# A change to a kernel

A Trainium2 kernel in Tile for eight cores. Each change is traced through the code before it is run; then its result is given, and at the end why.

## The inputs

From the reference program:

~~~python
D_MODEL = 1024
BATCH = 1
SEQ = 512
DEPTH = 2
DEC_BATCH = 1
DEC_SEQ = 256
PAST_LEN = 128
GRID_W = 64
CHUNK = 128
A_WIDTH = D_MODEL // 2
A_GROUPS = 4
A_GROUP_DIM = A_WIDTH // A_GROUPS
NA_HEADS = 8
NA_HEAD_DIM = (D_MODEL - A_WIDTH) // NA_HEADS
NA_WIDTH = NA_HEADS * NA_HEAD_DIM
NA_KH_MAX = 8
NA_KW = 16
DIFF_HEADS = 8
DIFF_HEAD_DIM = D_MODEL // DIFF_HEADS // 2
DIFF_WIDTH = DIFF_HEADS * 2 * DIFF_HEAD_DIM
D_FF = 4 * D_MODEL
Q_BLOCK = 128
LN_EPS = 1e-5
DEEPNORM_ALPHA = (2 * DEPTH) ** 0.25
DEEPNORM_BETA = (8 * DEPTH) ** -0.25
kernel_name = "hybrid_gmlp_natten_diffattn_encoder"
_first_inputs = setup_float32
_narrow_inputs = setup_float32
~~~

The reference program's inputs, by name, type and shape, before any split over the cores:

~~~text
x_prompt: bfloat16 [1, 512, 1024]
x_sample: bfloat16 [1, 256, 1024]
l0_w_in: bfloat16 [1024, 2560]
l0_w_out: bfloat16 [1024, 1024]
l0_gate_ln_g: bfloat16 [512]
l0_gate_ln_b: bfloat16 [512]
l0_w_spatial: bfloat16 [4, 128, 128]
l0_b_spatial: bfloat16 [4, 128]
l0_na_rpb: bfloat16 [8, 15, 31]
l0_ln1_g: bfloat16 [1024]
l0_ln1_b: bfloat16 [1024]
l0_w_ff1: bfloat16 [1024, 4096]
l0_w_ff2: bfloat16 [4096, 1024]
l0_ln2_g: bfloat16 [1024]
l0_ln2_b: bfloat16 [1024]
l1_w_in: bfloat16 [1024, 3072]
l1_w_out: bfloat16 [1024, 1024]
l1_lambda_q1: bfloat16 [64]
l1_lambda_k1: bfloat16 [64]
l1_lambda_q2: bfloat16 [64]
l1_lambda_k2: bfloat16 [64]
l1_subln_g: bfloat16 [128]
l1_ln1_g: bfloat16 [1024]
l1_ln1_b: bfloat16 [1024]
l1_w_ff1: bfloat16 [1024, 4096]
l1_w_ff2: bfloat16 [4096, 1024]
l1_ln2_g: bfloat16 [1024]
l1_ln2_b: bfloat16 [1024]
~~~

## The kernel

This version passes the check below. Parts that the changes do not touch are left out, as marked.

~~~python
import math
import ml_dtypes
import numpy as np
from concourse import bass, mybir
from concourse.kernels.custom_comms.operand import DstId, remote_transfer
from concourse.libnrt import PhysicalAddress, get_dma_mask_from_physical, logical_to_physical_core_id
BF = mybir.dt.bfloat16
F32 = mybir.dt.float32
ACT = mybir.ActivationFunctionType
ALU = mybir.AluOpType
AX = mybir.AxisListType
ALPHA = 4 ** 0.25
# ... lines 13 to 15 left out
NEG = -1.0e9
# ... lines 17 to 30 left out
def send(tc, cc, sem, peers):
    for arm in tc.SwitchCoreId([mybir.EngineType.Pool], n=256):
        me = arm.logical % 8
        todo = peers(me)
        if not todo:
            continue
        per = 16 // len(todo)
        taken, transfers = 0, []
        for rank, dst, src in todo:
            to = arm.logical - me + rank
            phys = logical_to_physical_core_id(to % 128, arm.node_id_4, trn_type="TRN2")
            pa = PhysicalAddress.from_phys(phys)
            free = get_dma_mask_from_physical(arm.pa.phys, phys) & ~taken
            lanes = sum(1 << e for e in [e for e in range(16) if free >> e & 1][:per])
            taken |= lanes
            transfers.append(
                remote_transfer(
                    dst_ids=[DstId(rid=pa.rid, pnc=pa.pnc)],
                    dma_engine_mask=lanes,
                    remote_sem=sem.sem,
                    src=src,
                    dst=dst,
                )
            )
        cc.remote_dma_fused(transfers)
def lanes_of(me, peer):
    return bin(get_dma_mask_from_physical(
        logical_to_physical_core_id(me, 0, trn_type="TRN2"),
# ... lines 59 to 77 left out
class Kernel:
    def __init__(self, tc, nc, sb, ps, dr, ins, outs):
        self.tc, self.nc, self.sb, self.ps, self.dr, self.ins, self.outs = tc, nc, sb, ps, dr, ins, outs
        self.pe, self.dve, self.act, self.pool, self.sp = nc.tensor, nc.vector, nc.scalar, nc.gpsimd, nc.sync
        self.bulk = []
    def T(self, shape, dt, name, tag=None, bufs=None):
        kw = {}
        if tag:
            kw["tag"] = tag
        if bufs:
            kw["bufs"] = bufs
        return self.sb.tile(shape, dt, name=name, **kw)
    def bank(self, shape, dt, name):
        return self.ps.tile(shape, dt, name=name, tag="bank", bufs=8)
    def sem(self):
        return self.sems.pop(0)
    def load_bulk(self, out, in_, gate=None, depth=3):
# ... lines 95 to 100 left out
    def wout_chunks(self, l):
        w = self.T([128, 8, 1024], BF, f"wo{l}", tag="wo")
        src = self.ins[f"l{l}_w_out"]
        chunks = []
        for q in range(8):
            if l == 0:
                h, c = q // 4, q % 4
                chunks.append(
                    (
                        w[64 * h : 64 * h + 64, 2 * c : 2 * c + 2],
                        src[512 * h + 128 * c : 512 * h + 128 * c + 128].rearrange("(r p) f -> p r f", p=64),
                    )
                )
            else:
                chunks.append((w[:, q], src[128 * q : 128 * q + 128]))
        return w, chunks
    def w1_chunks(self, l):
        w1, chunks = [], []
        for q in range(8):
            t = self.T([128, 8, 256], BF, f"w1_{l}_{q}", tag=f"w1_{q}")
            for h in range(2):
                src = self.ins[f"l{l}_w_ff1"][512 * h : 512 * h + 512, 256 * q : 256 * q + 256]
                chunks.append((t[:, 4 * h : 4 * h + 4], src.rearrange("(k p) c -> p k c", p=128)))
            w1.append(t)
        return w1, chunks
    def w2_chunks(self, l):
        w2, chunks = [], []
        for q in range(4):
            t = self.T([128, 16, 256], BF, f"w2_{l}_{q}", tag=f"w2_{q}")
            for h in range(4):
                src = self.ins[f"l{l}_w_ff2"][512 * h : 512 * h + 512, 256 * q : 256 * q + 256]
                chunks.append((t[:, 4 * h : 4 * h + 4], src.rearrange("(k p) c -> p k c", p=128)))
            w2.append(t)
        return w2, chunks
    def load_all(self, chunks, gate=None):
        for out, in_ in chunks:
            self.load_bulk(out, in_, gate)
            gate = None
    def warm(self, n):
# ... lines 140 to 292 stand in the diff
        pS = self.bank([128, 512], F32, "s_ps")
        self.pe.matmul(pS[:, 0:nk], lhsT, kT[:, c0 : c0 + nk], start=True, stop=True)
        return pS
    def biased(self, pS, nk, table):
        z = self.T([128, 512], F32, "z", bufs=4)
        nm = self.T([128, 1], F32, "nm", bufs=8)
        self.dve.tensor_tensor_reduce(
            z[:, 0:nk], pS[:, 0:nk], table, scale=-1.0, scalar=BIG, op0=ALU.add, op1=ALU.min, accum_out=nm[:]
        )
        return z, nm
    def soft(self, znm, nk, tag, su):
        z, nm = znm
        P = self.T([128, 512], BF, "P" + tag, bufs=2)
        self.act.activation(P[:, 0:nk], z[:, 0:nk], ACT.Exp, scale=-1.0, bias=nm[:], accum_out=su)
        return P
    def run(self):
        tc, nc, ins, outs, T, bank = self.tc, self.nc, self.ins, self.outs, self.T, self.bank
        pe, dve, act, pool, sp = self.pe, self.dve, self.act, self.pool, self.sp
# ... lines 311 to 320 stand in the diff
            src = ins["x_prompt"][0, 128 * i : 128 * i + 128] if i < 4 else ins["x_sample"][0, 128 * (i - 4) : 128 * (i - 4) + 128]
            sp.dma_start(out=t[:], in_=src)
            xn.append(t)
        win0 = T([128, 8, 5, 64], BF, "win0", tag="h")
        self.ones = ones = T([128, 128], BF, "ones")
        dve.memset(ones[:], 1.0 / 1024.0)
        self.warm(22)
        load_x(0)
# ... lines 329 to 337 stand in the diff
            sp.dma_start(
                out=win0[:, :, slot, :],
                in_=ins["l0_w_in"][:, bass.ds(pid * 64 + 512 * j, 64)].rearrange("(k p) c -> p k c", p=128),
            )
        for slot, j in ((0, 1), (1, 0), (2, 4)):
            load_win0(slot, j)
        for i in range(1, 4):
            load_x(i)
        load_win0(3, 2)
# ... lines 347 to 357 stand in the diff
        rev_d = nc.inline_tensor(rev.reshape(64, 256), name="rev_c")
        revt = T([64, 256], BF, "revt")
        act.dma_start(out=revt[:], in_=rev_d[:, :])
        msk = np.full((128, 64), NEG, np.float32)
        for p in range(128):
# ... lines 363 to 368 left out
        sp.dma_start(out=wsp[:], in_=ins["l0_w_spatial"][0])
        bsp = T([128, 1], BF, "bsp")
        sp.dma_start(out=bsp[:], in_=ins["l0_b_spatial"][0].unsqueeze(1))
        glg = T([128, 64], BF, "glg")
        sp.dma_start(out=glg[:], in_=ins["l0_gate_ln_g"][:].partition_broadcast(128))
        glb = T([128, 64], BF, "glb")
        sp.dma_start(out=glb[:], in_=ins["l0_gate_ln_b"][:].partition_broadcast(128))
# ... lines 376 to 380 left out
        pool.memset(b40[:], -20.0 * math.log(2.0))
        q0 = T([128, 768], BF, "q0", tag="q0")
        k0 = T([128, 768], BF, "k0", tag="k0")
        pool.memset(q0[64:128], 0.0)
        pool.memset(k0[64:128], 0.0)
# ... lines 386 to 393 stand in the diff
            self.sems = list(cc.sems)
            sem = self.sem
            xT = T([128, 8, 768], BF, "xT", tag="xT")
            vu = T([128, 6, 128], F32, "vu")
            V0 = T([128, 6, 64], BF, "V0")
            def flip(i):
                c = slice(128 * i, 128 * i + 128)
                for h in range(2):
                    pt = bank([128, 4, 128], BF, "xt_ps")
                    for k in range(4):
                        kk = 4 * h + k
                        pe.transpose(pt[:, k], xn[i][:, 128 * kk : 128 * kk + 128], ident[:])
                    if h == 0:
                        act.copy(xT[:, 0:4, c], pt[:])
                    else:
                        dve.tensor_copy(xT[:, 4:8, c], pt[:])
            def proj(i):
                c = slice(128 * i, 128 * i + 128)
                pv = bank([128, 192], F32, "v_ps")
                for k in range(8):
                    pe.matmul(pv[:], xT[:, k, c], win0[:, k, 0:3, :], start=(k == 0), stop=(k == 7))
# ... lines 415 to 425 stand in the diff
                dve.tensor_reduce(st[:, 0, a:b], vu[:, a:b, 0:64], axis=AX.X, op=ALU.add)
                dve.tensor_tensor(vsq[:, a:b], vu[:, a:b, 0:64], vu[:, a:b, 0:64], op=ALU.mult)
                dve.tensor_reduce(st[:, 1, a:b], vsq[:, a:b], axis=AX.X, op=ALU.add)
            def bias_table(a):
                pw = bank([128, 8, 64], F32, "w2_ps")
                n = 8 if a == 0 else 7
                pe.matmul(pw[:, 0:n], revt[:, 0:128], wrev[:, a : a + n], start=True, stop=False, skip_group_check=True)
                if a == 0:
                    pe.matmul(pw[:, 1:8], revt[:, 128:256], wrev[:, 0:7], start=False, stop=True, skip_group_check=True)
                else:
                    pe.matmul(pw[:], revt[:, 128:256], wrev[:, 7:15], start=False, stop=True, skip_group_check=True)
                dve.tensor_tensor(W2[:, a : a + 8], pw[:], mskt[:].unsqueeze(1).to_broadcast([128, 8, 64]), op=ALU.add)
            flip(0)
            self.warm(20)
            proj(0)
            flip(1)
            flip(2)
# ... lines 443 to 448 stand in the diff
            gate_stats(0, 4)
# ... lines 450 to 459 stand in the diff
            self.load_all(wo0_c)
            lnr = T([64, 128], BF, "lnr")
            n = 0
            for l in range(2):
                for nm in ("ln1_g", "ln1_b", "ln2_g", "ln2_b"):
                    sp.dma_start(out=lnr[n : n + 8], in_=ins[f"l{l}_{nm}"][:].rearrange("(m p) -> m p", p=128))
                    n += 8
            lamv = []
            for nm in ("q1", "k1", "q2", "k2"):
                t = T([128, 64], BF, f"lam{nm}")
                sp.dma_start(out=t[:], in_=ins[f"l1_lambda_{nm}"][:].partition_broadcast(128))
                lamv.append(t)
            sg = T([128, 128], BF, "sg")
            sp.dma_start(out=sg[:], in_=ins["l1_subln_g"][:].partition_broadcast(128))
            slope_d = nc.inline_tensor(np.array([[2.0 ** -(h + 1)] for h in range(8)], np.float32), name="slope_c")
            slope = T([128, 1], F32, "slope")
            sp.dma_start(out=slope[:], in_=slope_d[bass.ds(pid, 1), :].broadcast_to([128, 1]))
            self.load_all(w1_0c)
            w2_0, w2_0c = self.w2_chunks(0)
# ... lines 479 to 486 left out
            def tile_of(i):
                seq = 0 if i < 4 else 1
                c0, nk, kt0 = (0, 512, 0) if seq == 0 else (512, 256, 4)
                return i - 4 * seq, c0, nk, kt0, nk // 128
            S, P, PT = {}, {}, {}
            def na_s(i):
                a, c0, nk, kt0, nb = tile_of(i)
                S[i] = self.scores(q0[:, 128 * i : 128 * i + 128], k0, c0, nk)
            def na_bias(i):
                a, c0, nk, kt0, nb = tile_of(i)
                S[i] = self.biased(S[i], nk, W2f[:, (7 - 2 * a) * 64 : (7 - 2 * a) * 64 + nk])
            def na_soft(i):
                a, c0, nk, kt0, nb = tile_of(i)
# ... lines 500 to 522 left out
            def na_flip1(i):
                a, c0, nk, kt0, nb = tile_of(i)
                S[i] = pt = bank([128, 4, 128], BF, "pt_ps")
                for b in range(nb):
                    pe.transpose(pt[:, b], P[i][:, 128 * b : 128 * b + 128], ident[:])
            def na_flip2(i):
                a, c0, nk, kt0, nb = tile_of(i)
                PT[i] = T([128, 4, 128], BF, "PT", bufs=2)
                act.copy(PT[i][:, 0:nb], S[i][:, 0:nb])
            def na_out1(i):
                a, c0, nk, kt0, nb = tile_of(i)
                P[i] = po = bank([128, 64], F32, "o_ps")
                for b in range(nb):
                    pe.matmul(po[:], PT[i][:, b], V0[:, kt0 + b], start=(b == 0), stop=(b == nb - 1))
            def na_out2(i):
                rs = T([128, 1], F32, "rs", bufs=4)
                dve.reciprocal(rs[:], su0[:, i : i + 1])
                dve.tensor_scalar(mtok[:, i, 64:128], P[i][:], rs[:], None, op0=ALU.mult)
            gate = gate_norm()
            na_s(0)
# ... lines 543 to 551 stand in the diff
                if 0 <= t - 2:
                    na_out1(t - 2)
                if 0 <= t - 1 < 6:
                    na_flip1(t - 1)
                if t + 1 < 6:
                    na_bias(t + 1)
                if t == 0:
                    gate_stats(4, 6)
                    sg_ = sem()
                    n = cc.remote_dma_broadcast_einops(
                        st_all[:], st[:].rearrange("p a b -> p (a b)"), remote_sem=sg_, repeat="R p f -> S p R f"
                    )
                    cc.wait_inc(sg_, n, acquire=[st_all[:]])
                if t < 6:
                    na_soft(t)
                if 0 <= t - 1 < 6:
# ... lines 568 to 583 stand in the diff
            plc = bank([128, 64], BF, "lnc_ps")
            pe.transpose(plc[:], lnr[:], ident[0:64, 0:64])
            lnc = T([128, 64], F32, "lnc")
            act.copy(lnc[:], plc[:])
# ... lines 588 to 594 stand in the diff
                for h in range(2):
                    src = ins["l1_w_in"][512 * h : 512 * h + 512, bass.ds(pid * 128 + 1024 * j, 128)]
                    win1_c.append((win1[:, 4 * h : 4 * h + 4, j, :], src.rearrange("(k p) c -> p k c", p=128)))
            dist = T([128, 896], F32, "dist", tag="scr")
            pool.iota(dist[:], pattern=[[1, 896]], base=-384, channel_multiplier=-1, allow_small_or_imprecise_dtypes=True)
# ... lines 600 to 616 stand in the diff
                W["alibi"] = alibi = T([128, 896], F32, "alibi", tag="tab")
                dve.scalar_tensor_tensor(alibi[:], dist[:], -1.0, dist[:], op0=ALU.mult, op1=ALU.max)
            def between0():
                W["w1"], c = self.w1_chunks(1)
                self.load_all(c[:12])
                W["rest"] = c[12:]
                constants()
            def constants():
                nslope = T([128, 1], F32, "nslope")
                pool.tensor_scalar(nslope[:], slope[:], -1.0, None, op0=ALU.mult)
                sgf = T([128, 128], F32, "sgf")
                pool.tensor_scalar(sgf[:], sg[:], 1.0 - LAM_INIT, None, op0=ALU.mult)
                alibi = W["alibi"]
                dve.tensor_scalar(alibi[:], alibi[:], nslope[:], None, op0=ALU.mult)
                e = []
                for j in range(2):
                    prod = T([128, 64], F32, f"lprod{j}")
                    ls = T([128, 1], F32, f"ls{j}")
                    dve.tensor_tensor(prod[:], lamv[2 * j][:], lamv[2 * j + 1][:], op=ALU.mult)
                    dve.tensor_reduce(ls[:], prod[:], axis=AX.X, op=ALU.add)
                    le = T([128, 1], F32, f"le{j}")
                    act.activation(le[:], ls[:], ACT.Exp)
                    e.append(le)
                nlam = T([128, 1], F32, "nlam")
                dve.scalar_tensor_tensor(nlam[:], e[1][:], -LAM_INIT, e[0][:], op0=ALU.add, op1=ALU.subtract)
# ... lines 642 to 672 stand in the diff
            S, P, PT, O = {}, {}, {}, {}
            def da_s(i):
                a, c0, nk, kt0, nb = tile_of(i)
                S[i] = [self.scores(qz[n][:, 128 * i : 128 * i + 128], k1, c0, nk) for n in range(2)]
            def da_bias(i):
                a, c0, nk, kt0, nb = tile_of(i)
                tab = alibi[:, 384 - 128 * a : 384 - 128 * a + nk]
                S[i] = [self.biased(S[i][n], nk, tab) for n in range(2)]
            def da_soft(i):
                a, c0, nk, kt0, nb = tile_of(i)
# ... lines 683 to 700 stand in the diff
                dve.tensor_copy(PT[i][:, 0:nb], S[i][:, 0:nb])
            def da_out1(i):
# ... lines 703 to 709 stand in the diff
                lr = T([128, 1], F32, "lr", bufs=4)
                act.activation(lr[:], ssq[:, i : i + 1], ACT.Ln, scale=2.0 ** -47, bias=eps40[:])
# ... lines 712 to 718 stand in the diff
            da_s(1)
            da_bias(0)
            for t in range(10):
                if 0 <= t - 1 < 6:
# ... lines 723 to 779 stand in the diff
~~~

## The check

Each version is built for the chip and then run in the instruction-level simulator with its race detector on. The run must end, and the outputs must be finite and agree with the reference within bounds. A version can fail by a data race, a semaphore race, a deadlock, NaN or inf, wrong values, a read of memory that it has not written, or a refusal by the build. The simulator fills memory that was never written with NaN and refuses most reads of bytes that still belong to an earlier tile. Tile gives a tile its slot at its first write; tiles of one tag take their slots in the order in which the code first writes them, while other ready work may be reordered; a deadlock over slots is found when the kernel is built.

## Change 1, to the kernel above

~~~diff
--- before.py
+++ after.py
@@ -140,153 +140,142 @@
         pt = self.bank([128, 128], F32, "warm")
         for _ in range(n):
             self.pe.matmul(pt[:], self.ones[:], self.ones[:], start=True, stop=True)
-    def stats_mm(self, stat, y, sq, m):
-        self.pe.matmul(stat[:, 0, :], self.ones[:], y[:, m], start=(m == 0), stop=(m == 7), skip_group_check=True)
-        self.pe.matmul(stat[:, 1, :], self.ones[:], sq[:, m], start=False, stop=(m == 7), skip_group_check=True)
-    def layer_norm(self, y, stat, gcol, bcol, outs_, each=None):
+    def stats_mm(self, ysq):
+        stat = self.bank([128, 2, 48], F32, "op_stat")
+        for m in range(8):
+            self.pe.matmul(stat[:], self.ones[:], ysq[:, m], start=(m == 0), stop=(m == 7))
+        return stat
+    def layer_norm(self, ysq, stat, gcol, bcol, outs_, each=None):
         act, dve, T = self.act, self.dve, self.T
-        m2 = T([128, 96], F32, "ln_m2", bufs=2)
+        m2 = T([128, 48], F32, "ln_m2", bufs=2)
         act.activation(m2[:], stat[:, 0, :], ACT.Square)
-        var = T([128, 96], F32, "ln_var", bufs=2)
+        var = T([128, 48], F32, "ln_var", bufs=2)
         dve.scalar_tensor_tensor(var[:], stat[:, 1, :], EPS, m2[:], op0=ALU.add, op1=ALU.subtract)
-        lnv = T([128, 96], F32, "ln_lnv", bufs=2)
+        lnv = T([128, 48], F32, "ln_lnv", bufs=2)
         act.activation(lnv[:], var[:], ACT.Ln)
-        rstd = T([128, 96], BF, "ln_rstd", bufs=2)
+        rstd = T([128, 48], BF, "ln_rstd", bufs=2)
         act.activation(rstd[:], lnv[:], ACT.Exp, scale=-0.5)
-        d = T([128, 8, 96], BF, "ln_d")
-        for h in range(2):
-            s = slice(4 * h, 4 * h + 4)
-            dve.tensor_tensor(d[:, s], y[:, s], stat[:, 0, :].unsqueeze(1).to_broadcast([128, 4, 96]), op=ALU.subtract)
-            dve.tensor_tensor(d[:, s], d[:, s], rstd[:].unsqueeze(1).to_broadcast([128, 4, 96]), op=ALU.mult)
-            for m in range(4 * h, 4 * h + 4):
-                if m % 4 == 3 or m == 5:
+        d = T([128, 8, 48], BF, "ln_d", bufs=2)
+        dve.tensor_tensor(d[:], ysq[:, :, 0], stat[:, 0, :].unsqueeze(1).to_broadcast([128, 8, 48]), op=ALU.subtract)
+        for j in range(2):
+            sl = slice(4 * j, 4 * j + 4)
+            dve.tensor_tensor(d[:, sl], d[:, sl], rstd[:].unsqueeze(1).to_broadcast([128, 4, 48]), op=ALU.mult)
+            for m in range(4 * j, 4 * j + 4):
+                if m in (2, 5, 7):
                     act.activation(outs_[m], d[:, m], ACT.Identity, scale=gcol[:, m : m + 1], bias=bcol[:, m : m + 1])
                 else:
                     dve.tensor_scalar(outs_[m], d[:, m], gcol[:, m : m + 1], bcol[:, m : m + 1], op0=ALU.mult, op1=ALU.add)
             if each:
-                each(h)
+                each(j)
     def out_proj_ln(self, l, rc, wo, xres, cols, started=None):
         tc, cc = self.tc, self.cc
-        xp = self.x1p[l]
-        y = self.T([128, 8, 96], BF, "op_y", bufs=2)
-        sq = self.T([128, 8, 96], BF, "op_sq", bufs=1)
-        stat = self.bank([128, 2, 96], F32, "op_stat")
-        for q in range(4):
-            pt = self.bank([128, 2, 96], F32, "op_ps")
-            for m in range(2):
-                mm = 2 * q + m
+        def proj(h, q):
+            pt = self.bank([128, 4, 48], F32, "op_ps")
+            for m in range(4):
+                mm = 4 * q + m
                 for r in range(8):
-                    i = self.pe.matmul(pt[:, m], wo[:, r, 128 * mm : 128 * mm + 128], rc[:, r], start=(r == 0), stop=(r == 7))
-            if q == 0 and started:
-                started(i)
-            s = slice(2 * q, 2 * q + 2)
-            self.dve.scalar_tensor_tensor(y[:, s], xres[:, s], ALPHA, pt[:], op0=ALU.mult, op1=ALU.add)
-            self.act.activation(sq[:, s], y[:, s], ACT.Square)
-            if q:
-                for m in range(2 * q - 2, 2 * q):
-                    self.stats_mm(stat, y, sq, m)
-        for m in (6, 7):
-            self.stats_mm(stat, y, sq, m)
-        def exchange(h):
+                    i = self.pe.matmul(
+                        pt[:, m], wo[:, r, 128 * mm : 128 * mm + 128], rc[:, r, 48 * h : 48 * h + 48], start=(r == 0), stop=(r == 7)
+                    )
+            sl = slice(4 * q, 4 * q + 4)
+            self.dve.scalar_tensor_tensor(ysq[h][:, sl, 0], xres[h][:, sl], ALPHA, pt[:], op0=ALU.mult, op1=ALU.add)
+            self.act.activation(ysq[h][:, sl, 1], ysq[h][:, sl, 0], ACT.Square)
+            return i
+        def norm(h, stat):
+            xp = self.x1p[l][h]
+            self.layer_norm(ysq[h], stat, cols[0], cols[1], [xp[:, 0, m] for m in range(8)])
             s = self.sem()
-            send(tc, cc, s, lambda me: [(me ^ 1, xp[h][:, 1], xp[h][:, 0])])
-            cc.wait_inc(s, 16, acquire=[xp[h][:, 1]])
-        self.warm(36)
-        self.layer_norm(y, stat, cols[0], cols[1], [xp[m // 4][:, 0, m % 4] for m in range(8)], each=exchange)
+            send(tc, cc, s, lambda me: [(me ^ 1, xp[:, 1], xp[:, 0])])
+            cc.wait_inc(s, 16, acquire=[xp[:, 1]])
+        ysq = [self.T([128, 8, 2, 48], BF, "op_ysq", bufs=2) for h in range(2)]
+        i = proj(0, 0)
+        if started:
+            started(i)
+        proj(0, 1)
+        proj(1, 0)
+        stat = self.stats_mm(ysq[0])
+        proj(1, 1)
+        norm(0, stat)
+        stat = self.stats_mm(ysq[1])
+        self.warm(20)
+        norm(1, stat)
     def ffn(self, l, w1, w2, cols, dst, each=None, started=None, between=None):
         tc, cc, pe, act, dve, T = self.tc, self.cc, self.pe, self.act, self.dve, self.T
-        xp = self.x1p[l]
-        h = T([128, 16, 192], BF, f"h{l}", tag="h")
-        def mm1(pt, q, ks):
-            for k in ks:
-                for b in range(2):
-                    i = pe.matmul(
-                        pt[:, b],
-                        w1[q][:, k, 128 * b : 128 * b + 128],
-                        xp[k // 4][:, :, k % 4, :],
-                        start=(k == 0 and b == 0),
-                        stop=(k == 7),
-                        skip_group_check=True,
-                    )
-            return i
-        def relu2(pt, q):
-            r = T([128, 2, 192], F32, "f1_r", bufs=3)
-            act.activation(r[:], pt[:], ACT.Relu)
-            dve.tensor_tensor(h[:, 2 * q : 2 * q + 2], r[:], r[:], op=ALU.mult)
-        pts = [self.bank([128, 2, 192], F32, "f1_ps") for q in range(4)]
-        for q in range(4):
-            mm1(pts[q], q, range(4))
-        for q in range(4):
-            i = mm1(pts[q], q, range(4, 8))
-            if q == 0 and started:
-                started(i)
-            relu2(pts[q], q)
-        for q in range(4, 8):
-            pt = self.bank([128, 2, 192], F32, "f1_ps")
-            mm1(pt, q, range(8))
-            relu2(pt, q)
-        y = T([128, 8, 96], BF, "op_y", bufs=2)
-        sq = T([128, 8, 96], BF, "op_sq", bufs=1)
-        def mm2(pt, q, side, k0=0, k1=16):
-            for b in range(2):
-                for k in range(k0, k1):
+        hid = T([128, 16, 2, 96], BF, f"h{l}", tag="h")
+        for h in range(2):
+            xp = self.x1p[l][h]
+            for q in range(4):
+                pt = self.bank([128, 4, 96], F32, "f1_ps")
+                for b in range(4):
+                    for k in range(8):
+                        i = pe.matmul(
+                            pt[:, b],
+                            w1[2 * q + b // 2][:, k, 128 * (b % 2) : 128 * (b % 2) + 128],
+                            xp[:, :, k, :],
+                            start=(k == 0),
+                            stop=(k == 7),
+                        )
+                if h == 0 and q == 0 and started:
+                    started(i)
+                r = T([128, 4, 96], F32, "f1_r", bufs=3)
+                act.activation(r[:], pt[:], ACT.Relu)
+                dve.tensor_tensor(hid[:, 4 * q : 4 * q + 4, h], r[:], r[:], op=ALU.mult)
+        def mm2(h, side, q):
+            pt = self.bank([128, 4, 48], F32, "f2_ps")
+            for b in range(4):
+                w = w2[2 * q + b // 2]
+                for k in range(16):
                     pe.matmul(
                         pt[:, b],
-                        w2[q][:, k, 128 * b : 128 * b + 128],
-                        h[:, k, 96 * side : 96 * side + 96],
-                        start=(k == 0 and b == 0),
+                        w[:, k, 128 * (b % 2) : 128 * (b % 2) + 128],
+                        hid[:, k, h, 48 * side : 48 * side + 48],
+                        start=(k == 0),
                         stop=(k == 15),
-                        skip_group_check=True,
                     )
+            return pt
+        def partner(h, q):
+            pt = mm2(h, 1, q)
+            part = T([128, 4, 48], BF, "f2_part", bufs=4)
+            act.copy(part[:], pt[:])
+            s = self.sem()
+            rcv = self.prt[l][h][q]
+            send(tc, cc, s, lambda me: [(me ^ 1, rcv[:], part[:])])
+            cc.wait_inc(s, 16, acquire=[rcv[:]])
+        def own(h, q):
+            pt = mm2(h, 0, q)
+            t = T([128, 4, 48], F32, "f2_t", bufs=2)
+            sl = slice(4 * q, 4 * q + 4)
+            dve.scalar_tensor_tensor(t[:], self.x1p[l][h][:, 0, sl], ALPHA, self.prt[l][h][q][:], op0=ALU.mult, op1=ALU.add)
+            dve.tensor_tensor(ysq[h][:, sl, 0], t[:], pt[:], op=ALU.add)
+            act.activation(ysq[h][:, sl, 1], ysq[h][:, sl, 0], ACT.Square)
         if between:
             between()
-        pts = [self.bank([128, 2, 96], F32, "f2_ps") for q in range(2)]
-        for q in range(2):
-            mm2(pts[q], q, 1, 0, 12)
-        for q in range(4):
-            if q < 2:
-                pt = pts[q]
-                mm2(pt, q, 1, 12, 16)
-            else:
-                pt = self.bank([128, 2, 96], F32, "f2_ps")
-                mm2(pt, q, 1)
-            part = T([128, 2, 96], BF, "f2_part", bufs=4)
-            act.copy(part[:], pt[:])
-            s = self.sem()
-            rcv = self.prt[l][q]
-            send(tc, cc, s, lambda me: [(me ^ 1, rcv[:], part[:])])
-            cc.wait_inc(s, 16, acquire=[rcv[:]])
-        stat = self.bank([128, 2, 96], F32, "op_stat")
-        for q in range(4):
-            pt = self.bank([128, 2, 96], F32, "f2_ps")
-            mm2(pt, q, 0)
-            t = T([128, 2, 96], F32, "f2_t", bufs=2)
-            sl = slice(2 * q, 2 * q + 2)
-            dve.scalar_tensor_tensor(t[:], xp[q // 2][:, 0, 2 * (q % 2) : 2 * (q % 2) + 2], ALPHA, self.prt[l][q][:], op0=ALU.mult, op1=ALU.add)
-            dve.tensor_tensor(y[:, sl], t[:], pt[:], op=ALU.add)
-            act.activation(sq[:, sl], y[:, sl], ACT.Square)
-            if q:
-                for m in range(2 * q - 2, 2 * q):
-                    self.stats_mm(stat, y, sq, m)
-        for m in (6, 7):
-            self.stats_mm(stat, y, sq, m)
-        self.warm(36)
-        self.layer_norm(y, stat, cols[2], cols[3], [dst[:, m] for m in range(8)], each=each)
-    def turn(self, src_tok, h):
-        if h == 0:
-            self.mT = self.T([128, 768], BF, "mT", bufs=2)
-        pt = self.bank([128, 3, 128], BF, "mt_ps")
-        for i in range(3):
-            self.pe.transpose(pt[:, i], src_tok[:, 3 * h + i], self.ident[:])
-        if h == 0:
-            self.act.copy(self.mT[:, 0:384], pt[:])
-        else:
-            self.dve.tensor_copy(self.mT[:, 384:768], pt[:])
+        ysq = [T([128, 8, 2, 48], BF, "op_ysq", bufs=2) for h in range(2)]
+        for h in range(2):
+            partner(h, 0)
+            if h == 1:
+                stat = self.stats_mm(ysq[0])
+                self.layer_norm(ysq[0], stat, cols[2], cols[3], [dst[0][:, m] for m in range(8)], each=lambda j: each(0, j))
+            partner(h, 1)
+            own(h, 0)
+            own(h, 1)
+        stat = self.stats_mm(ysq[1])
+        self.layer_norm(ysq[1], stat, cols[2], cols[3], [dst[1][:, m] for m in range(8)], each=lambda j: each(1, j))
+    def turn(self, src_tok, seq):
+        if seq == 0:
+            self.mT = self.T([128, 8, 2, 48], BF, "mT", bufs=2)
+        n, t0, f0, f = ((4, 0, 0, 32), (2, 4, 32, 16))[seq]
+        pt = self.bank([128, n, 128], BF, "mt_ps")
+        for i in range(n):
+            self.pe.transpose(pt[:, i], src_tok[:, t0 + i], self.ident[:])
+        src = pt[:].rearrange("p i x -> p (i x)").rearrange("p (s h f) -> p s h f", s=8, h=2)
+        eng = self.act.copy if seq == 0 else self.dve.tensor_copy
+        eng(self.mT[:, :, :, f0 : f0 + f], src)
     def to_owner(self, rc):
         cc = self.cc
         s = self.sem()
         n = cc.remote_dma_broadcast_einops(
-            rc[:], self.mT[:].rearrange("p (s f) -> p s f", s=8), remote_sem=s, rearrange="R p S f -> S p R f"
+            rc[:], self.mT[:].rearrange("p s h f -> p s (h f)"), remote_sem=s, rearrange="R p S f -> S p R f"
         )
         cc.wait_inc(s, n, acquire=[rc[:]])
     def scores(self, lhsT, kT, c0, nk):
@@ -311,10 +300,10 @@
         st_all = T([128, 8, 12], F32, "st_all")
         rc0 = T([128, 8, 96], BF, "rc0")
         rc1 = T([128, 8, 96], BF, "rc1")
-        self.x1p = x1p = [[T([128, 2, 4, 96], BF, f"x1p{l}_{h}") for h in range(2)] for l in range(2)]
-        self.prt = prt = [[T([128, 2, 96], BF, f"prt{l}_{q}") for q in range(4)] for l in range(2)]
+        self.x1p = x1p = [[T([128, 2, 8, 48], BF, f"x1p{l}_{h}") for h in range(2)] for l in range(2)]
+        self.prt = prt = [[[T([128, 4, 48], BF, f"prt{l}_{h}_{q}") for q in range(2)] for h in range(2)] for l in range(2)]
         fin = T([128, 8, 1024], BF, "fin")
-        xT1 = fin[:, 0:6, :].rearrange("p a b -> p (a b)").rearrange("p (k t) -> p k t", k=8)
+        xT1 = fin[:, 0:6, :].rearrange("p a b -> p (a b)").rearrange("p (h j r k t) -> p h j r k t", h=2, j=2, r=8, k=4)
         xn = []
         def load_x(i):
             t = T([128, 1024], BF, f"xn{i}", tag="xn", bufs=5)
@@ -329,9 +318,11 @@
         ident_d = nc.inline_tensor(np.eye(128).astype(ml_dtypes.bfloat16), name="ident_c")
         self.ident = ident = T([128, 128], BF, "ident")
         act.dma_start(out=ident[:], in_=ident_d[:, :])
-        rpad = T([15, 160], BF, "rpad")
-        pool.memset(rpad[:], 0.0)
-        act.dma_start(out=rpad[:, 64:95], in_=ins["l0_na_rpb"][0])
+        rpb = ins["l0_na_rpb"][0].rearrange("a b -> (a b)").unsqueeze(0)
+        rdram = self.dr.tile([1, 640], BF, name="rdram")
+        pool.dma_start(out=rdram[:, 0:64], in_=rpb[:, 0:64])
+        pool.dma_start(out=rdram[:, 529:640], in_=rpb[:, 0:111])
+        act.dma_start(out=rdram[:, 64:529], in_=rpb)
         act.preload_act_table_set("gelu_apprx_tanh_and_others")
         pid = sp.partition_id()
         def load_win0(slot, j):
@@ -347,11 +338,9 @@
         load_win0(4, 3)
         load_x(4)
         load_x(5)
-        rdram = self.dr.tile([15, 160], BF, name="rdram")
         wrev = T([64, 15, 64], BF, "wrev")
         base = rdram[:]
-        pool.dma_start(out=rdram[:], in_=rpad[:])
-        pool.dma_start(out=wrev[:], in_=bass.AP(base.tensor, base.offset + 16, [[1, 64], [160, 15], [1, 64]]))
+        pool.dma_start(out=wrev[:], in_=bass.AP(base.tensor, base.offset + 16, [[1, 64], [31, 15], [1, 64]]))
         rev = np.zeros((64, 2, 128), ml_dtypes.bfloat16)
         for m in range(128):
             rev[63 - m % 64, m // 64, m] = 1.0
@@ -386,8 +375,8 @@
         W2 = T([128, 16, 64], F32, "W2", tag="tab")
         cm = tc.collective(
             replica_groups=GROUP,
-            shared_outs=[st_all[:], rc0[:], rc1[:], fin[:]] + [t[:] for l in prt + x1p for t in l],
-            sems=24,
+            shared_outs=[st_all[:], rc0[:], rc1[:], fin[:]] + [t[:] for l in prt for h in l for t in h] + [t[:] for l in x1p for t in l],
+            sems=28,
         )
         with cm as cc:
             self.cc = cc
@@ -415,11 +404,19 @@
                 act.activation(vu[:, i], pv[:, 0:128], ACT.Gelu_apprx_tanh)
                 dve.tensor_copy(V0[:, i], pv[:, 128:192])
             def qk(c0, n):
-                pq = bank([128, 512], F32, "qk_ps")
-                for k in range(8):
-                    pe.matmul(pq[:, 0:n], win0[:, k, 3:5, :], xT[:, k, c0 : c0 + n], start=(k == 0), stop=(k == 7))
-                act.activation(q0[0:64, c0 : c0 + n], pq[0:64, 0:n], ACT.Copy, scale=0.125)
-                dve.tensor_copy(k0[0:64, c0 : c0 + n], pq[64:128, 0:n])
+                half = n // 2
+                pq = []
+                for j in range(2):
+                    p = bank([128, 256], F32, "qk_ps")
+                    c = slice(c0 + half * j, c0 + half * j + half)
+                    for k in range(8):
+                        pe.matmul(p[:, 0:half], win0[:, k, 3:5, :], xT[:, k, c], start=(k == 0), stop=(k == 7))
+                    pq.append((p, c))
+                for j in range(2):
+                    p, c = pq[j]
+                    act.activation(q0[0:64, c], p[0:64, 0:half], ACT.Copy, scale=0.125)
+                    p, c = pq[1 - j]
+                    dve.tensor_copy(k0[0:64, c], p[64:128, 0:half])
             st = T([128, 2, 6], F32, "st")
             vsq = T([128, 6, 64], F32, "vsq", tag="gs")
             def gate_stats(a, b):
@@ -443,6 +440,10 @@
             proj(1)
             flip(3)
             proj(2)
+            bias_table(0)
+            bias_table(8)
+            pool.memset(W2[0:64, 15:16], NEG)
+            pool.memset(W2[64:128, 0:1], NEG)
             proj(3)
             flip(4)
             flip(5)
@@ -450,10 +451,6 @@
             proj(4)
             proj(5)
             act.preload_act_table_set("natural_log_exp_and_others")
-            bias_table(0)
-            bias_table(8)
-            pool.memset(W2[0:64, 15:16], NEG)
-            pool.memset(W2[64:128, 0:1], NEG)
             qk(0, 512)
             wo0, wo0_c = self.wout_chunks(0)
             w1_0, w1_0c = self.w1_chunks(0)
@@ -543,9 +540,11 @@
             na_s(1)
             qk(512, 256)
             na_bias(0)
-            xown = T([128, 8, 96], BF, "xown")
+            xown = T([128, 2, 8, 48], BF, "xown")
             pidp = pool.partition_id()
-            pool.tensor_copy(xown[:], xT[:, :, bass.ds(pidp * 96, 96)])
+            for h in range(2):
+                pool.tensor_copy(xown[:, h, :, 0:32], xT[:, :, bass.ds(pidp * 64 + 32 * h, 32)])
+                pool.tensor_copy(xown[:, h, :, 32:48], xT[:, :, bass.ds(pidp * 32 + (512 + 16 * h), 16)])
             for t in range(8):
                 if t + 2 < 6:
                     na_s(t + 2)
@@ -568,16 +567,17 @@
                     na_flip2(t - 1)
                 if 0 <= t - 2:
                     na_out2(t - 2)
+                if t == 3:
+                    next(gate)
                 if t == 4:
-                    next(gate)
-                if t == 5:
                     next(gate, None)
+                if t == 6:
                     pm = bank([128, 6, 64], F32, "mix_ps")
                     pe.matmul(pm[:], wsT[:], vl[:], start=True, stop=True)
                     dve.scalar_tensor_tensor(mtok[:, :, 0:64], pm[:], bsf[:], vu[:, :, 64:128], op0=ALU.add, op1=ALU.mult)
-                if t == 6:
+                if t == 7:
                     self.turn(mtok, 0)
-                if t >= 5:
+                if t >= 6:
                     self.warm(8)
             self.turn(mtok, 1)
             self.to_owner(rc0)
@@ -588,7 +588,7 @@
             cols0 = [lnc[:, 8 * v : 8 * v + 8] for v in range(4)]
             cols1 = [lnc[:, 8 * v : 8 * v + 8] for v in range(4, 8)]
             self.warm(20)
-            self.out_proj_ln(0, rc0, wo0, xown, cols0, started=lambda i: self.load_all(w2_0c[4:10], i))
+            self.out_proj_ln(0, rc0, wo0, [xown[:, h] for h in range(2)], cols0, started=lambda i: self.load_all(w2_0c[4:10], i))
             win1 = T([128, 8, 3, 128], BF, "win1", tag="xT")
             win1_c = []
             for j in range(3):
@@ -600,17 +600,16 @@
             qz = [T([128, 768], BF, f"qz{n}", tag=["q0", "qz1"][n]) for n in range(2)]
             pool.memset(qz[0][64:128], 0.0)
             pool.memset(qz[1][0:64], 0.0)
-            x2 = T([128, 8, 96], BF, "x2")
-            def gather(h):
-                for j in (2 * h, 2 * h + 1):
-                    s = sem()
-                    n = cc.remote_dma_broadcast_einops(
-                        xT1[:, 2 * j : 2 * j + 2].rearrange("p k (r f) -> p k r f", r=8),
-                        x2[:, 2 * j : 2 * j + 2],
-                        remote_sem=s,
-                        repeat="R p k f -> S p k R f",
-                    )
-                    cc.wait_inc(s, n, acquire=[xT1[:, 2 * j : 2 * j + 2]])
+            x2 = [T([128, 8, 48], BF, f"x2_{h}") for h in range(2)]
+            def gather(h, j):
+                s = sem()
+                n = cc.remote_dma_broadcast_einops(
+                    xT1[:, h, j].rearrange("p r k t -> p r (k t)"),
+                    x2[h][:, 4 * j : 4 * j + 4].rearrange("p k t -> p (k t)"),
+                    remote_sem=s,
+                    repeat="R p f -> S p R f",
+                )
+                cc.wait_inc(s, n, acquire=[xT1[:, h, j]])
             W = {}
             def started0(i):
                 self.load_all(w2_0c[10:] + win1_c, i)
@@ -642,31 +641,33 @@
                 W["sgf"], W["nlam"] = sgf, nlam
             self.ffn(0, w1_0, w2_0, cols0, x2, each=gather, started=started0, between=between0)
             w1_1, alibi, sgf, nlam = W["w1"], W["alibi"], W["sgf"], W["nlam"]
-            pqa = bank([128, 512], F32, "q1_ps")
-            pka = bank([128, 512], F32, "k1_ps")
-            pqk = bank([128, 2, 256], F32, "qk1_ps")
-            pva = bank([128, 4, 128], F32, "v1a_ps")
-            pvb = bank([128, 2, 128], F32, "v1b_ps")
-            for k in range(8):
-                f, l = k == 0, k == 7
-                pe.matmul(pqa[:], win1[:, k, 0], xT1[:, k, 0:512], start=f, stop=l)
-                pe.matmul(pka[:], win1[:, k, 1], xT1[:, k, 0:512], start=f, stop=l)
-                pe.matmul(pqk[:, 0], win1[:, k, 0], xT1[:, k, 512:768], start=f, stop=l, skip_group_check=True)
-                pe.matmul(pqk[:, 1], win1[:, k, 1], xT1[:, k, 512:768], start=False, stop=l, skip_group_check=True)
-                for i in range(6):
-                    dst = pva[:, i] if i < 4 else pvb[:, i - 4]
-                    last = pe.matmul(
-                        dst, xT1[:, k, 128 * i : 128 * i + 128], win1[:, k, 2], start=f and i in (0, 4), stop=l, skip_group_check=True
-                    )
-            w2_1, w2_1c = self.w2_chunks(1)
-            wo1, wo1_c = self.wout_chunks(1)
-            self.load_all(W["rest"] + wo1_c + w2_1c, last)
             k1 = T([128, 768], BF, "k1", tag="k0")
-            V1 = T([128, 6, 128], BF, "V1")
-            for n in range(2):
-                r = slice(64 * n, 64 * n + 64)
-                act.activation(qz[n][r, 0:512], pqa[r, :], ACT.Copy, scale=0.125)
-            dve.tensor_copy(k1[:, 0:512], pka[:])
+            V1 = T([128, 2, 3, 128], BF, "V1")
+            for h in range(2):
+                pq = bank([128, 8, 48], F32, "q1_ps")
+                pk = bank([128, 8, 48], F32, "k1_ps")
+                pv = bank([128, 3, 128], F32, "v1_ps")
+                for k in range(8):
+                    f, l = k == 0, k == 7
+                    x = xT1[:, h, k // 4, :, k % 4, :]
+                    last = pe.matmul(pq[:], win1[:, k, 0], x, start=f, stop=l)
+                    if h == 1 and k == 4:
+                        w2_1, w2_1c = self.w2_chunks(1)
+                        wo1, wo1_c = self.wout_chunks(1)
+                        self.load_all(W["rest"] + wo1_c + w2_1c[:6], last)
+                    pe.matmul(pk[:], win1[:, k, 1], x, start=f, stop=l)
+                    for g in range(3):
+                        xs = x[:, 4 * g : 4 * g + 4, 0:32] if g < 2 else x[:, :, 32:48]
+                        pe.matmul(pv[:, g], xs, win1[:, k, 2], start=f and g == 0, stop=l, skip_group_check=True)
+                for c0, n, f0 in ((0, 512, 0), (512, 256, 32)):
+                    f = n // 16
+                    def nat(t, rows):
+                        return t[rows, c0 : c0 + n].rearrange("p (r h t) -> p r h t", r=8, h=2)[:, :, h, :]
+                    for n_ in range(2):
+                        r = slice(64 * n_, 64 * n_ + 64)
+                        act.activation(nat(qz[n_], r), pq[r, :, f0 : f0 + f], ACT.Copy, scale=0.125)
+                    dve.tensor_copy(nat(k1, slice(0, 128)), pk[:, :, f0 : f0 + f])
+                dve.tensor_copy(V1[:, h], pv[:])
             dtok = T([128, 6, 128], BF, "dtok", tag="mtok")
             su1 = T([128, 2, 6], F32, "su1")
             ssq = T([128, 6], F32, "ssq")
@@ -683,18 +684,23 @@
                 P[i] = [self.soft(S[i][n], nk, "ab"[n], su1[:, n, i : i + 1]) for n in range(2)]
             D, R = {}, {}
             def da_mix(i):
+                eng = pool if i < 4 else dve
                 R[i] = r = T([128, 2], F32, "recip", bufs=6)
                 dve.reciprocal(r[:], su1[:, :, i])
                 ratio = T([128, 1], F32, "ratio", bufs=4)
-                pool.tensor_scalar(ratio[:], su1[:, 0, i : i + 1], r[:, 1:2], nlam[:], op0=ALU.mult, op1=ALU.mult)
+                eng.tensor_scalar(ratio[:], su1[:, 0, i : i + 1], r[:, 1:2], nlam[:], op0=ALU.mult, op1=ALU.mult)
                 D[i] = T([128, 128], BF, "D", bufs=3)
-                pool.tensor_scalar(D[i][:], ident[:], ratio[:], None, op0=ALU.mult)
+                eng.tensor_scalar(D[i][:], ident[:], ratio[:], None, op0=ALU.mult)
+            def keys(Pn, i, b):
+                if i < 4:
+                    return Pn[:, 0:512].rearrange("q (g r h t) -> q g r h t", g=2, r=4, h=2)[:, b % 2, :, b // 2, :]
+                return Pn[:, 0:256].rearrange("q (r h t) -> q r h t", r=8, h=2)[:, :, b, :]
             def da_flip1(i):
                 a, c0, nk, kt0, nb = tile_of(i)
                 S[i] = pt = bank([128, 4, 128], F32, "dpt_ps")
                 for b in range(nb):
-                    pe.matmul(pt[:, b], P[i][0][:, 128 * b : 128 * b + 128], ident[:], start=True, stop=False)
-                    pe.matmul(pt[:, b], P[i][1][:, 128 * b : 128 * b + 128], D[i][:], start=False, stop=True)
+                    pe.matmul(pt[:, b], keys(P[i][0], i, b), ident[:], start=True, stop=False)
+                    pe.matmul(pt[:, b], keys(P[i][1], i, b), D[i][:], start=False, stop=True)
             def da_flip2(i):
                 a, c0, nk, kt0, nb = tile_of(i)
                 PT[i] = T([128, 4, 128], BF, "PT", bufs=2)
@@ -703,7 +709,8 @@
                 a, c0, nk, kt0, nb = tile_of(i)
                 O[i] = po = bank([128, 128], F32, "do_ps")
                 for b in range(nb):
-                    pe.matmul(po[:], PT[i][:, b], V1[:, kt0 + b], start=(b == 0), stop=(b == nb - 1))
+                    v = V1[:, b // 2, b % 2] if i < 4 else V1[:, b, 2]
+                    pe.matmul(po[:], PT[i][:, b], v, start=(b == 0), stop=(b == nb - 1))
             def da_sq(i):
                 junk = T([128, 128], BF, "junk", bufs=1)
                 act.activation(junk[:], O[i][:], ACT.Square, scale=R[i][:, 0:1], accum_out=ssq[:, i : i + 1])
@@ -712,7 +719,7 @@
                 rr = T([128, 1], F32, "rr", bufs=4)
                 act.activation(rr[:], lr[:], ACT.Exp, scale=-0.5, bias=b40[:])
                 D[i] = sc = T([128, 1], F32, "sc", bufs=4)
-                pool.tensor_tensor(sc[:], rr[:], R[i][:, 0:1], op=ALU.mult)
+                (pool if i < 4 else dve).tensor_tensor(sc[:], rr[:], R[i][:, 0:1], op=ALU.mult)
             def da_norm(i):
                 dve.scalar_tensor_tensor(dtok[:, i], O[i][:], D[i][:], sgf[:], op0=ALU.mult, op1=ALU.mult)
             da_s(0)
@@ -723,57 +730,49 @@
                     da_mix(t - 1)
                 if 0 <= t - 3 < 6:
                     da_out1(t - 3)
+                if t + 2 < 6:
+                    da_s(t + 2)
                 if 0 <= t - 1 < 6:
                     da_flip1(t - 1)
-                if t + 2 < 6:
-                    da_s(t + 2)
                 if t + 1 < 6:
                     da_bias(t + 1)
                 if t < 6:
                     da_soft(t)
-                if t == 0:
-                    dve.tensor_copy(V1[:, 0:4], pva[:])
-                    for n in range(2):
-                        r = slice(64 * n, 64 * n + 64)
-                        act.activation(qz[n][r, 512:768], pqk[r, 0], ACT.Copy, scale=0.125)
-                    dve.tensor_copy(k1[:, 512:768], pqk[:, 1])
-                    dve.tensor_copy(V1[:, 4:6], pvb[:])
                 if 0 <= t - 2 < 6:
                     da_flip2(t - 2)
                 if 0 <= t - 3 < 6:
                     da_sq(t - 3)
                 if 0 <= t - 4:
                     da_norm(t - 4)
-                if t == 7:
+                if t == 8:
                     self.turn(dtok, 0)
                 if t >= 7:
                     self.warm(8)
             self.turn(dtok, 1)
             self.to_owner(rc1)
             self.warm(24)
-            self.out_proj_ln(1, rc1, wo1, x2, cols1)
-            xo = T([128, 8, 96], BF, "xo")
-            fo = T([96, 1024], BF, "fo")
+            self.out_proj_ln(1, rc1, wo1, x2, cols1, started=lambda i: self.load_all(w2_1c[6:], i))
+            xo = [T([128, 8, 48], BF, f"xo{h}") for h in range(2)]
             total = sum(min(16, lanes_of(me, 0)) for me in range(1, 8))
-            def finish(h):
-                pt = bank([96, 4, 128], BF, "fin_ps")
+            y0 = outs[0][0].rearrange("(c h t) f -> t c h f", h=2, t=32)
+            y1 = outs[1][0].rearrange("(c h t) f -> t c h f", h=2, t=16)
+            def finish(h, j):
+                row = 64 * h
+                pt = bank([48, 4, 128], BF, "fin_ps")
                 for m in range(4):
-                    pe.transpose(pt[:, m], xo[:, 4 * h + m], ident[:])
-                c = slice(512 * h, 512 * h + 512)
-                dve.tensor_copy(fo[:, c], pt[:])
+                    pe.transpose(pt[:, m], xo[h][:, 4 * j + m], ident[:])
+                c = slice(512 * j, 512 * j + 512)
+                dve.tensor_copy(fin[row : row + 48, 0, c], pt[:])
                 s = sem()
-                send(tc, cc, s, lambda me: [] if me == 0 else [(0, fin[0:96, me, c], fo[:, c])])
+                send(tc, cc, s, lambda me: [] if me == 0 else [(0, fin[row : row + 48, me, c], fin[row : row + 48, 0, c])])
                 for arm in tc.SwitchCoreId([mybir.EngineType.Pool], n=256):
                     if arm.logical % 8 == 0:
-                        cc.wait_inc(s, total, acquire=[fin[0:96, 1:8, c]])
+                        cc.wait_inc(s, total, acquire=[fin[row : row + 48, 1:8, c]])
+                if h == 0 and j == 0:
+                    return
+                if h == 0:
+                    c = slice(0, 1024)
+                with tc.If(pid == 0):
+                    sp.dma_start(out=y0[:, :, h, c], in_=fin[row : row + 32, :, c])
+                    sp.dma_start(out=y1[:, :, h, c], in_=fin[row + 32 : row + 48, :, c])
             self.ffn(1, w1_1, w2_1, cols1, xo, each=finish)
-        y0 = outs[0][0]
-        y1 = outs[1][0]
-        with tc.If(pid == 0):
-            for h in range(2):
-                c = slice(512 * h, 512 * h + 512)
-                sp.dma_start(out=y0[0:96, c], in_=fo[:, c])
-                sp.dma_start(out=y0[96:480, c].rearrange("(r p) f -> p r f", p=96), in_=fin[0:96, 1:5, c])
-                sp.dma_start(out=y0[480:512, c], in_=fin[0:32, 5, c])
-                sp.dma_start(out=y1[0:64, c], in_=fin[32:96, 5, c])
-                sp.dma_start(out=y1[64:256, c].rearrange("(r p) f -> p r f", p=96), in_=fin[0:96, 6:8, c])
~~~

### Trace

1. Hunks in order.
- `stats_mm`, `layer_norm`, `out_proj_ln`, `ffn`, `turn`, `to_owner`: the 96-token block splits into halves of 48. Tags `op_ysq` and `ln_d` get bufs=2; `x1p`, `prt`, `mT` get new shapes.
- `xT1` becomes a view (h j r k t) of `fin`.
- `rdram` becomes flat [1,640]; `rpad` goes; `wrev` row stride goes from 160 to 31.
- sems go from 24 to 28.
- `qk` uses two banks; the bias tables move earlier; `xown` is four copies.
- The gate, mix and turn steps move.
- `gather` is per (h, j); Q/K/V run per half; `V1` is [128,2,3,128]; `keys` permutes.
- `da_mix` and the `sc` multiply use DVE for i≥4; `da_s` moves before `da_flip1`.
- The last two-thirds of `w2_1c` load later; `finish` is per (h, j), with the output DMAs inside it.

2. Bias source. `rpb` has 15·31 = 465 elements, and 64+465 = 529, so the three DMAs tile 0..639 exactly. The largest `wrev` index is 16+63+14·31+63 = 576. Element (p,a,c) reads 64+31a+(p+c−48). For p+c−48 in 0..30 that is row a of the table, as before. Outside that range the old value was zero and is now a neighbouring finite entry. Does that leak? Those are column distances beyond 15, which a 16-wide window cannot reach, and `mskt` (filled from NEG) is added in `bias_table`. The lines that fill the allowed part of `msk` are left out. The read goes through `base.tensor`, as before, with writers now on two queues; Tile orders it by tile history.

3. Moved `bias_table`. `pw` and `W2` are written before the two `pool.memset(W2...)`, which follow in code. PE may stall for `wrev`, but that DMA chain needs no PE result.

4. `qk(0,512)`: half = 256, with p0 on columns 0..255 and p1 on 256..511 in separate banks. ACT takes j while DVE takes 1−j; each bank is read by both, and Tile serializes same-bank pairs. `qk(512,256)` covers 512..639 and 640..767. With S[0] and S[1] held, four banks are live.

5. Token map. Core pid owns prompt tokens 64·pid+32h+t and sample tokens 512+32·pid+16h+t. `xown` uses exactly those starts; pid=7, h=1 gives 480..511 and 752..767. `turn` seq 0 splits 512 as s=8, h=2, f=32; seq 1 splits 256 as 8·2·16 into f0=32. `rc[:, r, 48h:48h+48]` is therefore half h. The four views agree.

6. Turn times. At t=7 `na_out2(5)` has been issued, and the mix at t=6 wrote columns 0..63. At t=8 `da_norm(4)` has been issued, so tiles 0..3 exist. The inner lines of `gate_norm` are left out; its two `next` calls still precede the mix.

7. PSUM groups. `proj` completes r=0..7 for m before it starts m+1; a later `start` clears bits, not data, as the Trainium skill states for PSUM, so finished slices survive. The largest tile is 4·96·4 = 1536 bytes. `pv` uses `start` only at k=0, g=0; g=1 and 2 then find clear bits and overwrite. `stat` is one group of 96 columns.

8. FFN indices. Hidden block 4q+b uses `w1[2q+b//2]`, columns 128(b%2); q=3, b=3 gives w1[7], block 15. `mm2` uses `w2[2q+b//2]`; q=1, b=3 gives w2[3], block 7. `xp[:, :, k, :]` is 2·48 columns, side-major, matching `48 * side`.

9. `op_ysq` has two slots. Out-proj writes ysq[0], then ysq[1]; FFN reuses them, first through `own(0,0)`. Both earlier readers end in `norm`, earlier in code. Could the exchange cycle? Each `partner` sends before it waits. `partner(1,1)` comes after the `gather(0,*)` waits, but those need only `own(0,*)`, whose partials were sent in `partner(0,*)`. No cycle.

10. Semaphores popped: stats 1, to_owner 1, norm 2, partner 4, gather 4, to_owner 1, norm 2, partner 4, finish 4. The sum is 23 of 28. Each is popped once and has one wait target.

11. `xT1`: 2·2·8·4·48 = 6144 = 6·1024. `gather(h,j)` puts 192 elements per rank at [h,j,r]; x2[h] blocks 4j..4j+3 are written before `each(j)`. The Q read `xT1[:, h, k//4, :, k%4, :]` is 8·48 = 384 columns, matching `pq`.

12. Key order. `V1[:, h, g]` for g<2 has rows r=4g..4g+3, t=0..31; g=2 has all r, t=0..15. `keys` for i<4 takes g=b%2, h=b//2, and `v` is `V1[:, b//2, b%2]`. For i≥4 both take h=b, g=2. Queries and keys go back to natural order through `nat`, so alibi still fits. Is a two-level stationary operand such as [128,4,32] legal? The skill's SBUF text describes an operand as a start address with step and count pairs, dim 0 alone giving partitions; both levels step inside the row and give 128 columns.

13. Banks in the second attention. When `dpt_ps(t-1)` is first written, the bound on live tiles is S[t+1] 2, S[t+2] 2, O[t-3], O[t-4], dpt(t-2), itself: 8. Both S[t+2] and O[t-4] exist at no t (t≤3 against t≥4), so t=3 gives 7. `z`: two at t and two at t+1, four slots. `Pa`/`Pb`: flip1(t−1) precedes soft(t), two slots.

14. Weights. `w2_1c` has 16 chunks; 0..5 load in the Q/K/V phase and 6..15 from `started` of out-proj 1, before FFN 1 reads them. `W["rest"]` is loaded too. The old w2 readers are all in FFN 0.

15. `finish`. The PSUM tile starts at partition 0 and its copy lands at 0..47 or 64..111, both starts on a quadrant. Could another core write core 0's `fin` while it still reads `xT1`? Sender k acts after its `rc1` wait, which needs core 0's `mT`, which depends on every Q, K and V product. That chain orders it. Slot 0 is written only locally; remote data land in slots 1..7.

16. Output. h=0, j=0 returns; h=0, j=1 writes columns 0..1023 after both waits; h=1 writes each half. Rows 64c+32h+t and 32c+16h+t match step 5, so every output element is written once. `tc.If(pid == 0)` now stands inside the collective; it still holds only SP DMAs.

17. Space: per partition `op_y`+`op_sq` at 4608 bytes become 3072; `fo` (2048) is gone; `ln_d` is 2·768, equal to the old one. No growth.

18. No printed line yields a fault. The riskiest new access is the remote reuse of `fin` in the earlier `finish(0, j)`; `cc.wait_inc(s, n, acquire=[rc[:]])` in `to_owner` closes it. Left uncertain are builder rules on the two-level weights and on the conditional inside the collective. The forecast is a pass.

Verdict before the run: it passes the check (chance of passing: 74 in 100).

### Result

The version was refused by the build.

~~~text
AssertionError: matmul: the stationary operand (lhsT) lowers to [[8192, 128], [192, 4], [1, 32]], which must be a [K, M] pattern with exactly one free dimension (got 3 dims including the partition dim); slice or rearrange lhsT so its free dims merge (the compiler back end: "RHS AP can only have one free dimension")
~~~

## Trying a fix

The message refuses a `lhsT` with two free dims. `fin` has rows of 8·1024 = 8192 elements. `x = xT1[:, h, k // 4, :, k % 4, :]` steps ranks by 4·48 = 192, so `x[:, 4 * g : 4 * g + 4, 0:32]` is exactly [192, 4], [1, 32]. The change's `xs` line passes it as stationary operand; g=2 gives [192, 8], [1, 16]. `keys` repeats the slip in both `da_flip1` matmuls: [64, 4], [1, 32] and [32, 8], [1, 16]. Each stationary operand needs one free dim. Computing V like K, with `win1` stationary and `x` moving, removes the first. Storing it through `nat` and transposing plain 128-column blocks gives V natural key order, so contiguous slices of `P` cure the second too. Packing only `x` would leave `keys` refused.

~~~diff
--- before.py
+++ after.py
@@ -643,9 +643,10 @@
             w1_1, alibi, sgf, nlam = W["w1"], W["alibi"], W["sgf"], W["nlam"]
             k1 = T([128, 768], BF, "k1", tag="k0")
-            V1 = T([128, 2, 3, 128], BF, "V1")
+            vT = T([128, 768], BF, "vT")
+            V1 = T([128, 6, 128], BF, "V1")
             for h in range(2):
                 pq = bank([128, 8, 48], F32, "q1_ps")
                 pk = bank([128, 8, 48], F32, "k1_ps")
-                pv = bank([128, 3, 128], F32, "v1_ps")
+                pv = bank([128, 8, 48], F32, "v1_ps")
                 for k in range(8):
                     f, l = k == 0, k == 7
@@ -657,7 +658,5 @@
                         self.load_all(W["rest"] + wo1_c + w2_1c[:6], last)
                     pe.matmul(pk[:], win1[:, k, 1], x, start=f, stop=l)
-                    for g in range(3):
-                        xs = x[:, 4 * g : 4 * g + 4, 0:32] if g < 2 else x[:, :, 32:48]
-                        pe.matmul(pv[:, g], xs, win1[:, k, 2], start=f and g == 0, stop=l, skip_group_check=True)
+                    pe.matmul(pv[:], win1[:, k, 2], x, start=f, stop=l)
                 for c0, n, f0 in ((0, 512, 0), (512, 256, 32)):
                     f = n // 16
@@ -668,5 +667,9 @@
                         act.activation(nat(qz[n_], r), pq[r, :, f0 : f0 + f], ACT.Copy, scale=0.125)
                     dve.tensor_copy(nat(k1, slice(0, 128)), pk[:, :, f0 : f0 + f])
-                dve.tensor_copy(V1[:, h], pv[:])
+                    dve.tensor_copy(nat(vT, slice(0, 128)), pv[:, :, f0 : f0 + f])
+            pvt = bank([128, 6, 128], BF, "vt_ps")
+            for i in range(6):
+                pe.transpose(pvt[:, i], vT[:, 128 * i : 128 * i + 128], ident[:])
+            dve.tensor_copy(V1[:], pvt[:])
             dtok = T([128, 6, 128], BF, "dtok", tag="mtok")
             su1 = T([128, 2, 6], F32, "su1")
@@ -692,14 +695,10 @@
                 D[i] = T([128, 128], BF, "D", bufs=3)
                 eng.tensor_scalar(D[i][:], ident[:], ratio[:], None, op0=ALU.mult)
-            def keys(Pn, i, b):
-                if i < 4:
-                    return Pn[:, 0:512].rearrange("q (g r h t) -> q g r h t", g=2, r=4, h=2)[:, b % 2, :, b // 2, :]
-                return Pn[:, 0:256].rearrange("q (r h t) -> q r h t", r=8, h=2)[:, :, b, :]
             def da_flip1(i):
                 a, c0, nk, kt0, nb = tile_of(i)
                 S[i] = pt = bank([128, 4, 128], F32, "dpt_ps")
                 for b in range(nb):
-                    pe.matmul(pt[:, b], keys(P[i][0], i, b), ident[:], start=True, stop=False)
-                    pe.matmul(pt[:, b], keys(P[i][1], i, b), D[i][:], start=False, stop=True)
+                    pe.matmul(pt[:, b], P[i][0][:, 128 * b : 128 * b + 128], ident[:], start=True, stop=False)
+                    pe.matmul(pt[:, b], P[i][1][:, 128 * b : 128 * b + 128], D[i][:], start=False, stop=True)
             def da_flip2(i):
                 a, c0, nk, kt0, nb = tile_of(i)
@@ -710,6 +709,5 @@
                 O[i] = po = bank([128, 128], F32, "do_ps")
                 for b in range(nb):
-                    v = V1[:, b // 2, b % 2] if i < 4 else V1[:, b, 2]
-                    pe.matmul(po[:], PT[i][:, b], v, start=(b == 0), stop=(b == nb - 1))
+                    pe.matmul(po[:], PT[i][:, b], V1[:, kt0 + b], start=(b == 0), stop=(b == nb - 1))
             def da_sq(i):
                 junk = T([128, 128], BF, "junk", bufs=1)
~~~

All remaining printed stationary operands have one free dim, and V keeps a single effective rounding to bf16. `vT` adds 1536 bytes per partition, below the 3584 freed by `op_y`, `op_sq` and `fo`. The transposes take one 1536-byte bank after six projection banks, whose readers all precede them in the code. The first refusal may have hidden a fault in the conditional output inside the collective or in the reuse of `fin`; that is the main doubt. Chance of passing: 72 in 100.

The patched version passed the check.

The run confirms that the build accepts `win1[:, k, 2]` with `x` moving and that values agree; no chip ran it. The patch cures the fault. It gives up the split `V1[:, h]` and the permuted keys: V is still projected per half, but its six transposes and the copy into `V1` wait for both halves. That `keys` alone would be refused follows from the rule; no run tested it alone. No other printed place needs mending.

## Why change 1 failed

The rule comes from the message: a matmul's stationary operand may have one free dimension, so its free steps must merge. The step and count pairs that the Trainium skill's SBUF page describes are the general form of an operand; the limit on a matmul's stationary operand is narrower. Before the change these lines took single runs of 128 columns, such as `xT1[:, k, 128 * i : 128 * i + 128]`. As the moving operand, `x` may keep its two free dimensions.

On a chip. The build refuses this version, so no program exists and nothing reaches a chip.

The trace in hindsight. Step 12 asked the right question, "Is a two-level stationary operand such as [128,4,32] legal?", and closed it with the general text on operand patterns, taking that text's description of steps as permission for a matmul's weights. The printed code gave a warning: the earlier stationary operands, such as `lhsT` in `scores` and `P[i][0][:, 128 * b : 128 * b + 128]`, all lay in one run. Step 18 is therefore wrong that no printed line yields a fault, since the `xs` line and `keys` both do. It still listed the point as uncertain but ranked the reuse of `fin` as riskier; the patched version passed with that reuse and with the conditional inside the collective unchanged.

Three smaller slips: step 1 calls the late part of `w2_1c` two-thirds, but it is 10 of 16 chunks. Step 9 argues that each `partner` sends before it waits, yet `cc.wait_inc` here holds no engine; later accesses to `rcv` wait. The lack of a cycle stands. Step 7 calls 1536 bytes the largest tile, which is true only of the PSUM tiles that the change adds or reshapes: `s_ps` and `dpt_ps` take 2048 bytes, which is still one bank. The counts of 23 semaphores and of seven banks at t=3 hold.

To carry over. When a change reorders the layout of a tensor, write out the steps of every slice used as a matmul's stationary operand: its free dimensions must merge into a single step, even where the same slice would serve as the moving operand.
